# A change to a kernel

A Trainium2 kernel in Tile for eight cores. Each change is traced through the code before it is run; then its result is given, and at the end why.

## The inputs

From the reference program:

~~~python
D_MODEL = 2048
BATCH = 1
SEQ = 256
DEPTH = 1
N_META = 16
CHUNK = 64
MIX_WIDTH = D_MODEL
GLA_WIDTH = MIX_WIDTH // 2
POOL_WIDTH = MIX_WIDTH - GLA_WIDTH
GLA_HEADS = 4
GLA_DV = GLA_WIDTH // GLA_HEADS
GLA_DK = GLA_DV // 2
GLA_KW = GLA_HEADS * GLA_DK
GATE_RANK = 16
GATE_TAU = 16.0
POOL_WINDOWS = (2, 4, 8, 16)
POOL_GROUPS = len(POOL_WINDOWS)
POOL_GC = POOL_WIDTH // POOL_GROUPS
D_FF = 4 * D_MODEL
EPS = 1e-6
SPLIT_POINTS = (
    GLA_KW,
    2 * GLA_KW,
    2 * GLA_KW + GLA_WIDTH,
    2 * GLA_KW + 2 * GLA_WIDTH,
    2 * GLA_KW + 2 * GLA_WIDTH + GATE_RANK,
)
D_IN = 2 * GLA_KW + 2 * GLA_WIDTH + GATE_RANK + POOL_WIDTH
kernel_name = "hybrid_gla_multiscale_pool_meta"
_drawn_inputs = setup_float32
def setup_float32(seed: int = 0) -> dict:
    key = jax.random.key(0)
    ks = jax.random.split(key, 16)
    f32 = jnp.float32
    nrm = lambda k, shape, s: jax.random.normal(k, shape, f32) * s
    return {
        "x": nrm(ks[0], (BATCH, SEQ, D_MODEL), 1.0),
        "meta_tokens": nrm(ks[1], (N_META, D_MODEL), 1.0),
        "norm1_w": 1.0 + nrm(ks[2], (DEPTH, D_MODEL), 0.02),
        "w_in": nrm(ks[3], (DEPTH, D_MODEL, D_IN), D_MODEL ** -0.5),
        "gate_w2": nrm(ks[4], (DEPTH, GATE_RANK, GLA_KW), GATE_RANK ** -0.5),
        "gate_b": nrm(ks[5], (DEPTH, GLA_KW), 0.1),
        "gla_norm_w": 1.0 + nrm(ks[6], (DEPTH, GLA_DV), 0.02),
        "pool_w": nrm(ks[7], (DEPTH, POOL_GROUPS, POOL_GC, POOL_GC), POOL_GC ** -0.5),
        "pool_scale": 1.0 + nrm(ks[8], (DEPTH, POOL_WIDTH), 0.1),
        "w_out": nrm(ks[9], (DEPTH, MIX_WIDTH, D_MODEL), MIX_WIDTH ** -0.5),
        "norm2_w": 1.0 + nrm(ks[10], (DEPTH, D_MODEL), 0.02),
        "mlp_w1": nrm(ks[11], (DEPTH, D_MODEL, D_FF), D_MODEL ** -0.5),
        "mlp_w2": nrm(ks[12], (DEPTH, D_FF, D_MODEL), D_FF ** -0.5),
        "final_norm_w": 1.0 + nrm(ks[13], (D_MODEL,), 0.02),
    }
def setup_float32(seed=0):
    import zlib
    import numpy as np
    out = dict(_drawn_inputs(seed))
    spreads = {}
    factors = {'norm1_w': 3.012,
     'gate_b': 3.486,
     'gla_norm_w': 20.308,
     'norm2_w': 10.806,
     'final_norm_w': 21.343,
     'pool_scale': 3.202}
    for name, (base, spread) in spreads.items():
        noise = np.random.default_rng([zlib.crc32(name.encode()), seed]).standard_normal(out[name].shape)
        drawn = base * np.exp(spread * noise) if base else spread * noise
        out[name] = __import__('jax').numpy.asarray(drawn.astype(out[name].dtype))
    for name, factor in factors.items():
        out[name] = (out[name] * factor).astype(out[name].dtype)
    return out
def setup_inputs():
    return {k: jnp.asarray(v).astype(jnp.bfloat16) for k, v in setup_float32(0).items()}
~~~

## The kernel

This version passes the check below.

~~~python
import ml_dtypes
import numpy as np
from concourse import mybir, bass
F32 = mybir.dt.float32
BF = mybir.dt.bfloat16
I32 = mybir.dt.int32
ALU = mybir.AluOpType
ACTF = mybir.ActivationFunctionType
AX = mybir.AxisListType
GROUPS = [list(range(8))]
EPS = 1e-6
D = 2048
KT = 16
def input_shard_spec():
    ax = ("core_a", "core_b", "hbm")
    head = ("core_a", "core_b")
    return {
        "gate_w2": (None, None, head),
        "gate_b": (None, head),
        "gla_norm_w": (None, "hbm"),
        "pool_w": (None, head, "hbm", None),
        "pool_scale": (None, head),
        "w_out": (None, None, ax),
        "norm2_w": (None, ax),
        "mlp_w1": (None, None, ax),
        "mlp_w2": (None, ax, None),
        "final_norm_w": (ax,),
    }
def _tables():
    ident = np.eye(128, dtype=np.float32)
    causal = (np.arange(128)[:, None] <= np.arange(128)[None, :]).astype(np.float32)
    sel8 = np.zeros((128, 16), np.float32)
    for p in range(128):
        sel8[p, p // 8] = 1.0
    common = np.concatenate([ident, causal, sel8], axis=1)
    per = np.zeros((8, 128, 640), np.float32)
    for pid in range(8):
        w = (2, 4, 8, 16)[pid // 2]
        cur = np.zeros((128, 128), np.float32)
        prev = np.zeros((128, 128), np.float32)
        for t in range(128):
            for u in range(t - w + 1, t + 1):
                if u >= 0:
                    cur[u, t] += 1.0 / w
                else:
                    prev[128 + u, t] += 1.0 / w
            cur[t, t] -= 1.0
        half = pid // 4
        per[pid, :, 128 * half:128 * half + 128] = ident
        per[pid, :, 256:384] = cur
        per[pid, :, 384:512] = prev
        per[pid, 0:16, 512:640] = prev[112:128]
    return common.astype(ml_dtypes.bfloat16), per.astype(ml_dtypes.bfloat16)
def kernel(tc, ins, outs):
    nc = tc.nc
    x, meta, w_in = ins["x"], ins["meta_tokens"], ins["w_in"]
    out = outs[0]
    common_np, per_np = _tables()
    c_tab = nc.inline_tensor(common_np, name="common_table")
    p_tab = nc.inline_tensor(per_np, name="core_table")
    from contextlib import ExitStack
    with ExitStack() as es:
        W = es.enter_context(tc.sbuf_pool(name="w", bufs=1))
        psT = es.enter_context(tc.psum_pool(name="psT", bufs=4))
        psA = es.enter_context(tc.psum_pool(name="psA", bufs=4))
        def sb(shape, dt, name, tag=None):
            return W.tile(shape, dt, name=name, tag=tag or name)
        def pt(shape, dt, name):
            return psT.tile(shape, dt, name=name, tag="T")
        def pa(shape, name):
            return psA.tile(shape, F32, name=name, tag="A")
        NB = 4
        C0 = 192
        NR = [144, 128]
        COL = [0, 144]
        poolG = [sb([128, 8, 256], BF, f"poolG{b}") for b in range(2)]
        glaG = [sb([128, 8, 130], BF, f"glaG{b}") for b in range(2)]
        hG = [sb([128, 8, 258], BF, f"hG{b}") for b in range(2)]
        rG = [[sb([128, 8, 64], BF, f"rG{b}_{j}") for j in range(NB)] for b in range(2)]
        fG = [[sb([128, 8, C0], BF, f"fGa{b}"), sb([128, 8, 260 - C0], BF, f"fGb{b}")] for b in range(2)]
        pA = [sb([128, 8, NR[b]], BF, f"pA{b}") for b in range(2)]
        pB = [sb([128, 8, NR[b]], BF, f"pB{b}") for b in range(2)]
        rA = [sb([128, 8, NR[b]], BF, f"rA{b}") for b in range(2)]
        rB = [sb([128, 8, NR[b]], BF, f"rB{b}") for b in range(2)]
        shared = [t[:] for t in rA + rB + poolG + glaG + hG + rG[0] + rG[1] + fG[0] + fG[1]]
        cc = es.enter_context(tc.collective(replica_groups=GROUPS, shared_outs=shared, sems=22))
        es.enter_context(tc.manual_schedule())
        sems = list(cc.sems)
        def gather(dst, src):
            s = sems.pop()
            inc = cc.remote_dma_broadcast_einops(dst[:].bitcast(I32), src[:].bitcast(I32), remote_sem=s, repeat="R p f -> S p R f")
            cc.wait_inc(s, inc, acquire=[dst[:]])
        def a2a(dst, src):
            s = sems.pop()
            inc = cc.remote_dma_broadcast_einops(dst[:], src[:], remote_sem=s, rearrange="R p S c -> S p R c")
            cc.wait_inc(s, inc, acquire=[dst[:]])
        AHEAD = 3
        stream = []
        def paced(out_, in_):
            d = nc.sync.dma_start(out=out_, in_=in_)
            if len(stream) >= AHEAD:
                tc.add_manual_dep(d.ins, stream[-AHEAD].ins.name,
                                  mybir.DependencyInfo(mybir.DependencyClass.Sync, mybir.DependencyReason.DATA), reason="pace")
            stream.append(d)
        ctab = sb([128, 272], BF, "ctab")
        xb = [sb([128, D], BF, f"x{b}") for b in range(2)]
        xm = sb([16, D], BF, "xm")
        xm8 = sb([128, 256], BF, "xm8")
        n1r = sb([16, 128], BF, "n1r")
        wg = sb([128, KT, 16], BF, "wg")
        win = sb([128, KT, 512], BF, "win")
        gw2 = sb([16, 128], BF, "gw2")
        gbr = sb([1, 128], BF, "gbr")
        vecs = sb([5, 128], BF, "vecs")
        ptab = sb([128, 640], BF, "ptab")
        pw = sb([128, 256], BF, "pw")
        wv = w_in[0].rearrange("(k p) c -> p k c", p=128)
        nc.scalar.dma_start(out=ctab[:], in_=c_tab[:, :])
        nc.scalar.dma_start(out=n1r[:], in_=ins["norm1_w"][0, :].rearrange("(k p) -> k p", p=128))
        nc.scalar.dma_start(out=xm[:], in_=meta[:, :])
        nc.scalar.dma_start(out=xm8[:], in_=meta[:, :].rearrange("r (c f) -> (r c) f", f=256))
        nc.scalar.preload_act_table_set("natural_log_exp_and_others")
        for hf in range(2):
            nc.sync.dma_start(out=xb[0][:, hf * 1024:hf * 1024 + 1024], in_=x[0, 0:128, hf * 1024:hf * 1024 + 1024])
        pid = nc.sync.partition_id()
        col = pid * 512 + (pid + 2) // 8 * 16
        def load_win(k0, k1):
            nc.sync.dma_start(out=win[:, k0:k1, :], in_=wv[:, k0:k1, bass.ds(col, 512)])
        load_win(0, 4)
        nc.sync.dma_start(out=wg[:], in_=wv[:, :, 3072:3088])
        load_win(4, 9)
        nc.sync.dma_start(out=gw2[:], in_=ins["gate_w2"][0, :, :])
        nc.sync.dma_start(out=gbr[:], in_=ins["gate_b"][:, :])
        load_win(9, 14)
        load_win(14, 16)
        nc.sync.dma_start(out=xb[1][:], in_=x[0, 128:256, :])
        nc.sync.dma_start(out=ptab[:], in_=p_tab[bass.ds(pid, 1), :, :].rearrange("a p c -> p (a c)"))
        nc.sync.dma_start(out=pw[:], in_=ins["pool_w"][0, 0, :, :])
        nc.sync.dma_start(out=vecs[0:1, :], in_=ins["gla_norm_w"][:, :])
        nc.sync.dma_start(out=vecs[1:3, :], in_=ins["pool_scale"][0, :].rearrange("(a p) -> a p", p=128))
        nc.sync.dma_start(out=vecs[3:5, :], in_=ins["norm2_w"][0, :].rearrange("(a p) -> a p", p=128))
        wo = sb([128, 16, 256], BF, "wo")
        wov = ins["w_out"][0].rearrange("(k p) c -> p k c", p=128)
        xr = sb([128, 2, 256], BF, "xr")
        fnw = sb([128, 256], BF, "fnw")
        fnws = sb([128, 256], F32, "fnws")
        for k in (8, 12, 0, 4):
            paced(wo[:, k:k + 4], wov[:, k:k + 4])
        paced(xr[:], x[0].rearrange("(b p) c -> p b c", p=128)[:, :, bass.ds(pid * 256, 256)])
        w1 = [sb([128, KT, 256], BF, f"w1_{i}") for i in range(4)]
        w1v = ins["mlp_w1"][0].rearrange("(k p) c -> p k c", p=128)
        for i in range(4):
            for k in range(0, KT, 4):
                paced(w1[i][:, k:k + 4], w1v[:, k:k + 4, i * 256:(i + 1) * 256])
        w2 = [sb([128, 2, D], BF, f"w2_{i}") for i in range(2)]
        w2v = ins["mlp_w2"][0].rearrange("(m p) c -> p m c", p=128)
        def load_w2(i, dst):
            for m in range(2):
                for c in range(0, D, 1024):
                    paced(dst[:, m, c:c + 1024], w2v[:, 2 * i + m, c:c + 1024])
        for i in range(2):
            load_w2(i, w2[i])
        zero = sb([128, 256], BF, "zero")
        nc.gpsimd.memset(zero[:], 0.0)
        def warm(n):
            ps = pt([128, 256], F32, "warm")
            for _ in range(n):
                nc.tensor.matmul(ps[:], zero[:, 0:128], zero[:], start=True, stop=True)
        onesf = sb([128, 128], F32, "onesf")
        nc.gpsimd.memset(onesf[:], 1.0)
        onesb = sb([128, 144], BF, "onesb")
        nc.gpsimd.memset(onesb[:], 1.0)
        epsb = {}
        for n_ in (256, D):
            epsb[n_] = sb([128, 1], F32, f"eps{n_}")
            nc.gpsimd.memset(epsb[n_][:], n_ * EPS)
        sT = [sb([128, 128], BF, f"sT{b}") for b in range(2)]
        for b in range(2):
            nc.gpsimd.memset(sT[b][:], 0.0)
        ident = ctab[:, 0:128]
        identf = sb([128, 128], F32, "identf")
        causal = sb([128, 128], I32, "causal")
        sel8 = sb([128, 16], F32, "sel8")
        nc.gpsimd.tensor_copy(sel8[:], ctab[:, 256:272])
        nc.gpsimd.tensor_copy(identf[:], ident)
        nc.gpsimd.tensor_copy(causal[:], ctab[:, 128:256])
        mI = [ptab[:, 0:128], ptab[:, 128:256]]
        tcur, tprev, tprev16 = ptab[:, 256:384], ptab[:, 384:512], ptab[0:16, 512:640]
        def vec_cols(src, n, name, scale=1.0):
            ps = pt([128, 16], BF, "psvec")
            nc.tensor.transpose(ps[:, 0:n], src[0:n, :], ident[0:n, 0:n])
            t = sb([128, n], F32, name)
            nc.vector.tensor_scalar(out=t[:], in0=ps[:, 0:n], scalar1=scale, scalar2=None, op0=ALU.mult)
            return t
        xT = sb([128, KT, 272], BF, "xT")
        junk = sb([128, D], BF, "junk")
        R = sb([128, 272], F32, "R")
        dg = sb([128, 2, 128], F32, "dg")
        dgm = sb([16, 16], F32, "dgm")
        rstd = [sb([128, 1], F32, f"rstd{b}") for b in range(2)]
        rm = sb([16, 1], F32, "rm")
        def rsq(dst, src, n):
            nc.scalar.activation(dst, src, ACTF.Ln, bias=epsb[n][0:dst.shape[0], :])
            nc.scalar.activation(dst, dst, ACTF.Exp, scale=-0.5)
        def trans_x(b, half):
            ps = pt([128, 8, 128], BF, "psx")
            for k8 in range(8):
                k = half * 8 + k8
                nc.tensor.transpose(ps[:, k8, :], xb[b][:, k * 128:(k + 1) * 128], ident)
            return ps
        def evac_x(b, half, ps, act=False):
            c0 = 16 + 128 * b
            if act:
                for k8 in range(8):
                    nc.scalar.activation(xT[:, 8 * half + k8, c0:c0 + 128], ps[:, k8, :], ACTF.Copy, scale=n1[:, 8 * half + k8:8 * half + k8 + 1])
            else:
                nc.vector.tensor_tensor(out=xT[:, 8 * half:8 * half + 8, c0:c0 + 128], in0=ps[:],
                                        in1=n1[:, 8 * half:8 * half + 8].unsqueeze(2).to_broadcast([128, 8, 128]), op=ALU.mult)
        def stats(b):
            ss = sb([128, 1], F32, f"ss{b}")
            nc.scalar.activation(junk[:], xb[b][:], ACTF.Square, accum_out=ss[:])
            rsq(rstd[b][:], ss[:], D)
        def make_R(b):
            ps = pt([128, 144], F32, "psR")
            nc.vector.tensor_scalar(out=dg[:, b, :], in0=identf[:], scalar1=rstd[b][:], scalar2=None, op0=ALU.mult)
            if b == 0:
                nc.vector.tensor_scalar(out=dgm[:], in0=identf[0:16, 0:16], scalar1=rm[:], scalar2=None, op0=ALU.mult)
                nc.tensor.matmul(ps[:, 0:16], onesf[0:16, :], dgm[:], start=True, stop=True)
                nc.tensor.matmul(ps[:, 16:144], onesf[:], dg[:, 0, :], start=True, stop=True)
                nc.vector.tensor_copy(R[:, 0:144], ps[:])
            else:
                nc.tensor.matmul(ps[:, 0:128], onesf[:], dg[:, 1, :], start=True, stop=True)
                nc.vector.tensor_copy(R[:, 144:272], ps[:, 0:128])
        def proj_mm(ps, b, blk, k0, k1):
            n, c0 = NR[b], COL[b]
            for k in range(k0, k1):
                nc.tensor.matmul(ps[:], win[:, k, blk * 128:blk * 128 + 128], xT[:, k, c0:c0 + n], start=(k == 0), stop=(k == KT - 1))
        def send_proj(b, pss):
            n = NR[b]
            dA = pA[b][:].rearrange("p (i d) c -> p i d c", d=2)
            dB = pB[b][:].rearrange("p (d i) c -> p i d c", d=2)
            for dst in (dA, dB):
                for blk in range(4):
                    src = pss[blk][:].unsqueeze(1).to_broadcast([128, 2, n])
                    if blk % 2 == 0:
                        nc.scalar.copy(dst[:, blk], src)
                    else:
                        nc.vector.tensor_copy(dst[:, blk], src)
                if dst is dA:
                    a2a(rA[b], pA[b])
                else:
                    a2a(rB[b], pB[b])
        nat_m = sb([16, 256], BF, "nat_m")
        nat = [sb([128, 256], BF, f"nat{b}") for b in range(2)]
        def natural(b):
            o = NR[b] - 128
            for dst, r0, r1, rs in ([(nat_m, 0, 16, rm)] if b == 0 else []) + [(nat[b], o, o + 128, rstd[b])]:
                ps = pt([r1 - r0, 2, 128], F32, "psn")
                for vi in range(2):
                    for i in range(2):
                        nc.tensor.matmul(ps[:, vi, :], rB[b][:, 2 + 4 * vi + i, r0:r1], mI[i], start=(i == 0), stop=(i == 1))
                nc.scalar.activation(dst[:], ps[:].rearrange("p a c -> p (a c)"), ACTF.Copy, scale=rs[:])
        QS = 128.0 ** -0.5
        EQ = [sb([128, 128], F32, f"EQ{b}") for b in range(2)]
        EK = [sb([128, 128], F32, f"EK{b}") for b in range(2)]
        sc = [sb([128, 4], F32, f"sc{b}") for b in range(2)]
        Em = sb([128, 16], F32, "Em")
        gT = [sb([16, NR[b]], BF, f"gT{b}") for b in range(2)]
        def gate_proj(b):
            n = NR[b]
            psg = pt([16, 144], F32, "psg")
            for k in range(KT):
                nc.tensor.matmul(psg[:, 0:n], wg[:, k, :], xT[:, k, COL[b]:COL[b] + n], start=(k == 0), stop=(k == KT - 1))
            nc.vector.tensor_tensor(out=gT[b][:], in0=psg[:, 0:n], in1=R[0:16, COL[b]:COL[b] + n], op=ALU.mult)
        def gates(b):
            n = NR[b]
            o = n - 128
            pg = pt([128, 144], F32, "pg")
            nc.tensor.matmul(pg[:, 0:n], gw2[:], gT[b][:], start=True, stop=False)
            nc.tensor.matmul(pg[:, 0:n], gbr[:], onesb[0:1, 0:n], start=False, stop=True)
            ab = sb([128, n], F32, f"ab{b}")
            mn = sb([128, n], F32, f"mn{b}")
            nc.scalar.activation(ab[:], pg[:, 0:n], ACTF.Abs)
            nc.scalar.activation(ab[:], ab[:], ACTF.Exp, scale=-1.0)
            nc.scalar.activation(ab[:], ab[:], ACTF.Ln, bias=1.0)
            nc.vector.tensor_scalar(out=mn[:], in0=pg[:, 0:n], scalar1=0.0, scalar2=None, op0=ALU.min)
            G = sb([128, n], F32, f"G{b}")
            nc.vector.tensor_tensor_scan(out=G[:], data0=mn[:], data1=ab[:], initial=0.0, op0=ALU.add, op1=ALU.subtract)
            Gref = G[:, o + 63:o + 64]
            D_ = sb([128, 128], F32, f"D{b}")
            nc.vector.tensor_scalar(out=D_[:], in0=G[:, o:n], scalar1=Gref, scalar2=None, op0=ALU.subtract)
            E = sb([128, 2, 128], F32, f"E{b}")
            nc.scalar.activation(E[:, 1, :], D_[:], ACTF.Exp, scale=-1.0 / 16)
            nc.scalar.activation(E[:, 0, :], D_[:], ACTF.Exp, scale=1.0 / 16)
            c0 = 16 + 128 * b
            s = sc[b]
            if b == 0:
                G0 = G[:, 15:16]
                nc.vector.tensor_scalar(out=Em[:], in0=G[:, 0:16], scalar1=G0, scalar2=None, op0=ALU.subtract)
                nc.vector.tensor_tensor(out=s[:, 0:1], in0=Gref, in1=G0, op=ALU.subtract)
                nc.vector.tensor_tensor(out=s[:, 1:2], in0=G[:, n - 1:n], in1=Gref, op=ALU.subtract)
                nc.vector.tensor_tensor(out=s[:, 2:3], in0=G[:, n - 1:n], in1=G0, op=ALU.subtract)
                nc.scalar.activation(Em[:], Em[:], ACTF.Exp, scale=-1.0 / 16)
                nc.scalar.activation(s[:, 0:3], s[:, 0:3], ACTF.Exp, scale=1.0 / 16)
            else:
                nc.scalar.activation(s[:, 0:1], Gref, ACTF.Exp, scale=1.0 / 16)
            nc.vector.tensor_tensor(out=EK[b][:], in0=E[:, 1, :], in1=R[:, c0:c0 + 128], op=ALU.mult)
            nc.vector.scalar_tensor_tensor(out=EQ[b][:], in0=E[:, 0, :], scalar=QS, in1=R[:, c0:c0 + 128], op0=ALU.mult, op1=ALU.mult)
            if b == 0:
                nc.vector.tensor_tensor(out=Em[:], in0=Em[:], in1=R[:, 0:16], op=ALU.mult)
        ppay = [sb([128, 256], BF, f"ppay{b}") for b in range(2)]
        cv = [sb([128, 128], BF, f"cv{b}") for b in range(2)]
        def pool_conv(b):
            ps = pt([128, 128], F32, "psc")
            if b == 0:
                nc.tensor.matmul(ps[:], nat_m[:, 128:256], tprev16, start=True, stop=False)
            else:
                nc.tensor.matmul(ps[:], nat[0][:, 128:256], tprev, start=True, stop=False)
            nc.tensor.matmul(ps[:], nat[b][:, 128:256], tcur, start=False, stop=True)
            nc.vector.tensor_copy(cv[b][:], ps[:])
        def pool_mix(b):
            ps2 = pt([128, 2, 128], F32, "psp")
            for dh in range(2):
                nc.tensor.matmul(ps2[:, dh, :], pw[:, dh * 128:(dh + 1) * 128], cv[b][:], start=True, stop=True)
            for dh in range(2):
                nc.scalar.activation(ppay[b][:, dh * 128:(dh + 1) * 128], ps2[:, dh, :], ACTF.Copy, scale=vc[:, 1 + dh:2 + dh])
            gather(poolG[b], ppay[b])
        gpay = [sb([128, 130], BF, f"gpay{b}") for b in range(2)]
        S0 = sb([128, 128], F32, "S0")
        S1 = sb([128, 128], F32, "S1")
        ki = [sb([128, 128], BF, f"ki{b}") for b in range(2)]
        qd = [sb([128, 128], BF, f"qd{b}") for b in range(2)]
        Sb = [sb([128, 128], BF, f"Sb{b}") for b in range(2)]
        ke = sb([128, 16], BF, "ke")
        keT = sb([16, 128], BF, "keT")
        kn = sb([128, 128], BF, "kn")
        rr = [sb([128, 128], F32, f"rr{b}") for b in range(2)]
        er = [sb([128, 128], F32, f"er{b}") for b in range(2)]
        o2 = [sb([128, 128], BF, f"o2{b}") for b in range(2)]
        def gla_scores(b):
            o = NR[b] - 128
            nc.vector.tensor_tensor(out=ki[b][:], in0=rA[b][:, 1, o:o + 128], in1=EK[b][:], op=ALU.mult)
            nc.vector.tensor_tensor(out=qd[b][:], in0=rA[b][:, 0, o:o + 128], in1=EQ[b][:], op=ALU.mult)
            pss = pt([128, 128], F32, "pss")
            nc.tensor.matmul(pss[:], ki[b][:], qd[b][:], start=True, stop=True)
            nc.vector.copy_predicated(sT[b][:], causal[:], pss[:])
        def meta_keys():
            nc.vector.tensor_tensor(out=ke[:], in0=rA[0][:, 1, 0:16], in1=Em[:], op=ALU.mult)
            ps = pt([16, 128], BF, "pske")
            nc.tensor.transpose(ps[:], ke[:], ident)
            nc.vector.tensor_copy(keT[:], ps[:])
        def meta_state():
            ps0 = pt([128, 128], F32, "ps0")
            nc.tensor.matmul(ps0[:], keT[:], nat_m[:, 0:128], start=True, stop=True)
            nc.vector.tensor_scalar(out=Sb[0][:], in0=ps0[:], scalar1=sc[0][:, 0:1], scalar2=None, op0=ALU.mult)
            nc.vector.tensor_scalar(out=S0[:], in0=ps0[:], scalar1=sc[0][:, 2:3], scalar2=None, op0=ALU.mult)
        def gla_o(b):
            pso = pt([128, 128], F32, "pso")
            nc.tensor.matmul(pso[:], nat[b][:, 0:128], sT[b][:], start=True, stop=False)
            nc.tensor.matmul(pso[:], Sb[b][:], qd[b][:], start=False, stop=True)
            return pso
        def next_state():
            pskn = pt([128, 128], BF, "pskn")
            nc.tensor.transpose(pskn[:], ki[0][:], ident)
            nc.vector.tensor_copy(kn[:], pskn[:])
            psd = pt([128, 128], F32, "psd")
            nc.tensor.matmul(psd[:], kn[:], nat[0][:, 0:128], start=True, stop=True)
            nc.vector.scalar_tensor_tensor(out=S1[:], in0=psd[:], scalar=sc[0][:, 1:2], in1=S0[:], op0=ALU.mult, op1=ALU.add)
        def state_in():
            nc.vector.tensor_scalar(out=Sb[1][:], in0=S1[:], scalar1=sc[1][:, 0:1], scalar2=None, op0=ALU.mult)
        def gate_r(b):
            o = NR[b] - 128
            psr = pt([128, 128], F32, "psr")
            for i in range(2):
                nc.tensor.matmul(psr[:], mI[i], rB[b][:, 4 + i, o:o + 128], start=(i == 0), stop=(i == 1))
            c0 = 16 + 128 * b
            nc.vector.tensor_tensor(out=rr[b][:], in0=psr[:], in1=R[:, c0:c0 + 128], op=ALU.mult)
            nc.vector.tensor_scalar(out=er[b][:], in0=rr[b][:], scalar1=-80.0, scalar2=None, op0=ALU.max)
            nc.scalar.activation(er[b][:], er[b][:], ACTF.Exp, scale=-1.0)
            nc.vector.tensor_scalar(out=er[b][:], in0=er[b][:], scalar1=1.0, scalar2=None, op0=ALU.add)
            nc.vector.reciprocal(er[b][:], er[b][:])
            nc.vector.scalar_tensor_tensor(out=rr[b][:], in0=rr[b][:], scalar=glaw[:], in1=er[b][:], op0=ALU.mult, op1=ALU.mult)
        def gla_out(b, pso):
            nc.scalar.activation(o2[b][:], pso[:], ACTF.Square)
            nc.vector.tensor_tensor(out=gpay[b][:, 0:128], in0=pso[:], in1=rr[b][:], op=ALU.mult)
            pq = pt([128, 1], F32, "pq")
            nc.tensor.matmul(pq[:], o2[b][:], onesb[:, 0:1], start=True, stop=True)
            nc.vector.tensor_copy(gpay[b][:, 128:130].bitcast(F32), pq[:])
            gather(glaG[b], gpay[b])
        hres = [sb([128, 256], F32, f"hres{b}") for b in range(2)]
        hpay = [sb([128, 258], BF, f"hpay{b}") for b in range(2)]
        ysb = sb([128, 2, 4, 256], BF, "ysum")
        def wout_pool(b):
            pv = poolG[b][:].rearrange("p (g j) c -> p g j c", j=2)
            nc.vector.tensor_tensor(out=ysb[:, b], in0=pv[:, :, 0, :], in1=pv[:, :, 1, :], op=ALU.add)
            psp = pa([128, 256], "psp2")
            for i in range(8):
                g, dh = i // 2, i % 2
                nc.tensor.matmul(psp[:], ysb[:, b, g, dh * 128:(dh + 1) * 128], wo[:, 8 + i, :], start=(i == 0), stop=(i == 7))
            nc.vector.tensor_tensor(out=hres[b][:], in0=psp[:], in1=xr[:, b, :], op=ALU.add)
        def wout_gla(b):
            h = hres[b]
            ssg = glaG[b][:, :, 128:130].bitcast(F32).rearrange("p (h j) c -> p h (j c)", j=2)
            rh = sb([128, 4], F32, f"rh{b}")
            nc.vector.tensor_tensor(out=rh[:], in0=ssg[:, :, 0], in1=ssg[:, :, 1], op=ALU.add)
            rsq(rh[:], rh[:], 256)
            for hp in range(2):
                ph = pa([128, 2, 256], "ph")
                for h2 in range(2):
                    for j in range(2):
                        r = (hp * 2 + h2) * 2 + j
                        nc.tensor.matmul(ph[:, h2, :], glaG[b][:, r, 0:128], wo[:, r, :], start=(j == 0), stop=(j == 1))
                for h2 in range(2):
                    hd = hp * 2 + h2
                    nc.vector.scalar_tensor_tensor(out=h[:], in0=ph[:, h2, :], scalar=rh[:, hd:hd + 1], in1=h[:], op0=ALU.mult, op1=ALU.add)
            hb = sb([128, 256], BF, f"hb{b}")
            jk = sb([128, 256], BF, f"jk{b}")
            nc.scalar.activation(jk[:], h[:], ACTF.Square, accum_out=hpay[b][:, 256:258].bitcast(F32))
            nc.vector.tensor_copy(hb[:], h[:])
            ps = pt([128, 2, 128], BF, "pth")
            for ct in range(2):
                nc.tensor.transpose(ps[:, ct, :], hb[:, ct * 128:(ct + 1) * 128], ident)
            nc.vector.tensor_scalar(out=hpay[b][:, 0:128], in0=ps[:, 0, :], scalar1=vc[:, 3:4], scalar2=None, op0=ALU.mult)
            nc.scalar.activation(hpay[b][:, 128:256], ps[:, 1, :], ACTF.Copy, scale=vc[:, 4:5])
            gather(hG[b], hpay[b])
        aTb = sb([128, 2, 8, 128], BF, "aT")
        aT = [aTb[:, b] for b in range(2)]
        r2 = [sb([128, 1], F32, f"r2_{b}") for b in range(2)]
        def mlp1(b, mps):
            if 0 in mps:
                nc.vector.tensor_reduce(out=r2[b][:], in_=hG[b][:, :, 256:258].bitcast(F32).rearrange("p r c -> p (r c)"), axis=AX.X, op=ALU.add)
                nc.vector.tensor_scalar(out=r2[b][:], in0=r2[b][:], scalar1=1.0 / D, scalar2=EPS, op0=ALU.mult, op1=ALU.add)
                nc.vector.reciprocal(r2[b][:], r2[b][:])
            for mp in mps:
                ps = pa([128, 2, 128], "psu")
                for m2 in range(2):
                    for k in range(KT):
                        r, ct = k // 2, k % 2
                        nc.tensor.matmul(ps[:, m2, :], w1[mp][:, k, m2 * 128:(m2 + 1) * 128],
                                         hG[b][:, r, ct * 128:(ct + 1) * 128], start=(k == 0), stop=(k == KT - 1))
                up = sb([128, 2, 128], BF, f"up{b}_{mp}", tag=f"up{mp % 2}")
                nc.scalar.activation(up[:], ps[:], ACTF.Relu)
                nc.vector.tensor_tensor(out=aT[b][:, 2 * mp:2 * mp + 2, :], in0=up[:], in1=ps[:], op=ALU.mult)
        def w2r(m, j):
            return w2[m // 2][:, m % 2, :].rearrange("p (s j c) -> p s j c", s=8, j=NB)[:, :, j, :]
        def send_y(b, j, ps):
            pay = sb([128, 8, 64], BF, f"mp{b}_{j}")
            if j % 2 == 0:
                nc.scalar.activation(pay[:], ps[:], ACTF.Copy, scale=r2[b][:])
            else:
                nc.vector.tensor_scalar(out=pay[:], in0=ps[:], scalar1=r2[b][:], scalar2=None, op0=ALU.mult)
            a2a(rG[b][j], pay)
        def mlp2_stream(b):
            pss = [pa([128, 8, 64], "psm2") for _ in range(NB)]
            for m in range(8):
                for j in range(NB):
                    nc.tensor.matmul(pss[j][:], aT[b][:, m, :], w2r(m, j), start=(m == 0), stop=(m == 7))
            for j in range(NB):
                send_y(b, j, pss[j])
        def mlp2_piece(b, j):
            ps = pt([128, 8, 64], F32, "psm3")
            for m in range(8):
                nc.tensor.matmul(ps[:], aT[b][:, m, :], w2r(m, j), start=(m == 0), stop=(m == 7))
            send_y(b, j, ps)
        y = [sb([128, 256], F32, f"y{b}") for b in range(2)]
        fpay = [[sb([128, C0], BF, f"fpa{b}"), sb([128, 260 - C0], BF, f"fpb{b}")] for b in range(2)]
        psy = {}
        def sum_piece(b, j):
            if j == 0:
                psy[b] = pa([128, 256], "psy")
            for r in range(8):
                nc.tensor.matmul(psy[b][:, j * 64:(j + 1) * 64], ident, rG[b][j][:, r, :], start=(r == 0), stop=(r == 7))
        def send_f(b, part):
            c0, c1 = (0, C0) if part == 0 else (C0, 256)
            n = c1 - c0
            jk = sb([128, n], BF, f"jf{b}_{part}")
            nc.vector.tensor_tensor(out=y[b][:, c0:c1], in0=psy[b][:, c0:c1], in1=hres[b][:, c0:c1], op=ALU.add)
            nc.scalar.activation(jk[:], y[b][:, c0:c1], ACTF.Square,
                                 accum_out=fpay[b][1][:, 256 - C0 + 2 * part:256 - C0 + 2 * part + 2].bitcast(F32))
            nc.vector.tensor_tensor(out=fpay[b][part][:, 0:n], in0=y[b][:, c0:c1], in1=fnws[:, c0:c1], op=ALU.mult)
            gather(fG[b][part], fpay[b][part])
        def final(b):
            r3 = sb([128, 1], F32, f"r3_{b}")
            nc.vector.tensor_reduce(out=r3[:], in_=fG[b][1][:, :, 256 - C0:260 - C0].bitcast(F32), axis=AX.XY, op=ALU.add)
            rsq(r3[:], r3[:], D)
            ot = sb([128, 8, 256], BF, f"ot{b}", tag=f"x{b}")
            for half in range(2):
                r0, r1 = half * 4, half * 4 + 4
                nc.vector.tensor_scalar(out=ot[:, r0:r1, 0:C0], in0=fG[b][0][:, r0:r1, :], scalar1=r3[:], scalar2=None, op0=ALU.mult)
                nc.scalar.activation(ot[:, r0:r1, C0:256], fG[b][1][:, r0:r1, 0:256 - C0], ACTF.Copy, scale=r3[:])
                nc.sync.dma_start(out=out[0, b * 128:(b + 1) * 128, half * 1024:(half + 1) * 1024].rearrange("p (r c) -> p r c", c=256), in_=ot[:, r0:r1, :])
        warm(12)
        n1 = vec_cols(n1r, 16, "n1", D ** 0.5)
        t0 = trans_x(0, 0)
        stats(0)
        t1 = trans_x(0, 1)
        evac_x(0, 0, t0)
        ssm = sb([128, 1], F32, "ssm")
        nc.scalar.activation(junk[:, 0:256], xm8[:], ACTF.Square, accum_out=ssm[:])
        psm = pt([128, KT, 16], BF, "psm")
        for k in range(KT):
            nc.tensor.transpose(psm[:, k, :], xm[:, k * 128:(k + 1) * 128], ident[0:16, 0:16])
        nc.vector.tensor_tensor(out=xT[:, :, 0:16], in0=psm[:], in1=n1[:].unsqueeze(2).to_broadcast([128, KT, 16]), op=ALU.mult)
        evac_x(0, 1, t1)
        psz = pt([16, 1], F32, "psz")
        nc.tensor.matmul(psz[:], sel8[:], ssm[:], start=True, stop=True)
        rsq(rm[:], psz[:], D)
        make_R(0)
        warm(3)
        pp0 = [pa([128, 144], "pst") for _ in range(4)]
        def proj0(k0, k1):
            for k in range(k0, k1):
                for blk in range(4):
                    proj_mm(pp0[blk], 0, blk, k, k + 1)
        proj0(0, 4)
        gate_proj(0)
        proj0(4, 9)
        gates(0)
        proj0(9, 16)
        send_proj(0, pp0)
        t0 = trans_x(1, 0)
        t1 = trans_x(1, 1)
        stats(1)
        evac_x(1, 0, t0)
        gla_scores(0)
        meta_keys()
        vc = vec_cols(vecs, 5, "vc")
        glaw = sb([128, 1], F32, "glaw")
        nc.vector.tensor_scalar(out=glaw[:], in0=vc[:, 0:1], scalar1=16.0, scalar2=None, op0=ALU.mult)
        evac_x(1, 1, t1)
        natural(0)
        meta_state()
        pp1 = []
        for blk in range(4):
            pp1.append(pa([128, 128], "pst"))
        proj_mm(pp1[0], 1, 0, 0, KT)
        pool_conv(0)
        gate_r(0)
        pso0 = gla_o(0)
        pool_mix(0)
        gla_out(0, pso0)
        proj_mm(pp1[1], 1, 1, 0, KT)
        make_R(1)
        next_state()
        proj_mm(pp1[2], 1, 2, 0, KT)
        gate_proj(1)
        gates(1)
        proj_mm(pp1[3], 1, 3, 0, KT)
        send_proj(1, pp1)
        w2b = sb([128, 4, D], BF, "w2b", tag="win")
        for i in range(2):
            w2.append(w2b[:, 2 * i:2 * i + 2])
            load_w2(2 + i, w2[2 + i])
        paced(fnw[:], ins["final_norm_w"][:].partition_broadcast(128))
        state_in()
        wout_pool(0)
        wout_gla(0)
        gla_scores(1)
        natural(1)
        pool_conv(1)
        gate_r(1)
        pso1 = gla_o(1)
        pool_mix(1)
        gla_out(1, pso1)
        wout_pool(1)
        wout_gla(1)
        mlp1(0, [0, 1, 2, 3])
        mlp1(1, [0, 1, 2, 3])
        nc.vector.tensor_scalar(out=fnws[:], in0=fnw[:], scalar1=D ** 0.5, scalar2=None, op0=ALU.mult)
        mlp2_stream(0)
        mlp2_piece(1, 0)
        for j in range(4):
            sum_piece(0, j)
        send_f(0, 0)
        send_f(0, 1)
        mlp2_piece(1, 1)
        mlp2_piece(1, 2)
        sum_piece(1, 0)
        final(0)
        mlp2_piece(1, 3)
        sum_piece(1, 1)
        sum_piece(1, 2)
        send_f(1, 0)
        sum_piece(1, 3)
        send_f(1, 1)
        final(1)
~~~

## The check

Each version is built for the chip and then run in the instruction-level simulator with its race detector on. The run must end, and the outputs must be finite and agree with the reference within bounds. A version can fail by a data race, a semaphore race, a deadlock, NaN or inf, wrong values, a read of memory that it has not written, or a refusal by the build. The simulator fills memory that was never written with NaN and refuses most reads of bytes that still belong to an earlier tile. Tile gives a tile its slot at its first write; tiles of one tag take their slots in the order in which the code first writes them, while other ready work may be reordered; a deadlock over slots is found when the kernel is built.

## Change 1, to the kernel above

~~~diff
--- before.py
+++ after.py
@@ -96,8 +96,12 @@
             cc.wait_inc(s, inc, acquire=[dst[:]])
         AHEAD = 3
         stream = []
+        hold = []
         def paced(out_, in_):
             d = nc.sync.dma_start(out=out_, in_=in_)
+            if hold:
+                tc.add_manual_dep(d.ins, hold.pop().ins.name,
+                                  mybir.DependencyInfo(mybir.DependencyClass.Sync, mybir.DependencyReason.DATA), reason="exchange first")
             if len(stream) >= AHEAD:
                 tc.add_manual_dep(d.ins, stream[-AHEAD].ins.name,
                                   mybir.DependencyInfo(mybir.DependencyClass.Sync, mybir.DependencyReason.DATA), reason="pace")
@@ -127,8 +131,8 @@
         def load_win(k0, k1):
             nc.sync.dma_start(out=win[:, k0:k1, :], in_=wv[:, k0:k1, bass.ds(col, 512)])
         load_win(0, 4)
+        load_win(4, 9)
         nc.sync.dma_start(out=wg[:], in_=wv[:, :, 3072:3088])
-        load_win(4, 9)
         nc.sync.dma_start(out=gw2[:], in_=ins["gate_w2"][0, :, :])
         nc.sync.dma_start(out=gbr[:], in_=ins["gate_b"][:, :])
         load_win(9, 14)
@@ -144,24 +148,25 @@
         xr = sb([128, 2, 256], BF, "xr")
         fnw = sb([128, 256], BF, "fnw")
         fnws = sb([128, 256], F32, "fnws")
-        for k in (8, 12, 0, 4):
-            paced(wo[:, k:k + 4], wov[:, k:k + 4])
-        paced(xr[:], x[0].rearrange("(b p) c -> p b c", p=128)[:, :, bass.ds(pid * 256, 256)])
         w1 = [sb([128, KT, 256], BF, f"w1_{i}") for i in range(4)]
         w1v = ins["mlp_w1"][0].rearrange("(k p) c -> p k c", p=128)
-        for i in range(4):
-            for k in range(0, KT, 4):
-                paced(w1[i][:, k:k + 4], w1v[:, k:k + 4, i * 256:(i + 1) * 256])
         w2 = [sb([128, 2, D], BF, f"w2_{i}") for i in range(2)]
         w2v = ins["mlp_w2"][0].rearrange("(m p) c -> p m c", p=128)
         def load_w2(i, dst):
             for m in range(2):
                 for c in range(0, D, 1024):
                     paced(dst[:, m, c:c + 1024], w2v[:, 2 * i + m, c:c + 1024])
-        for i in range(2):
-            load_w2(i, w2[i])
+        def load_weights():
+            paced(xr[:], x[0].rearrange("(b p) c -> p b c", p=128)[:, :, bass.ds(pid * 256, 256)])
+            for k in (8, 12, 0, 4):
+                paced(wo[:, k:k + 4], wov[:, k:k + 4])
+            for i in range(4):
+                for k in range(0, KT, 4):
+                    paced(w1[i][:, k:k + 4], w1v[:, k:k + 4, i * 256:(i + 1) * 256])
+            for i in range(2):
+                load_w2(i, w2[i])
         zero = sb([128, 256], BF, "zero")
-        nc.gpsimd.memset(zero[:], 0.0)
+        nc.vector.memset(zero[:], 0.0)
         def warm(n):
             ps = pt([128, 256], F32, "warm")
             for _ in range(n):
@@ -208,9 +213,13 @@
                 k = half * 8 + k8
                 nc.tensor.transpose(ps[:, k8, :], xb[b][:, k * 128:(k + 1) * 128], ident)
             return ps
-        def evac_x(b, half, ps, act=False):
+        def evac_x(b, half, ps, act=False, q=None):
             c0 = 16 + 128 * b
-            if act:
+            if q is not None:
+                k0 = 8 * half + 4 * q
+                nc.vector.tensor_tensor(out=xT[:, k0:k0 + 4, c0:c0 + 128], in0=ps[:, 4 * q:4 * q + 4],
+                                        in1=n1[:, k0:k0 + 4].unsqueeze(2).to_broadcast([128, 4, 128]), op=ALU.mult)
+            elif act:
                 for k8 in range(8):
                     nc.scalar.activation(xT[:, 8 * half + k8, c0:c0 + 128], ps[:, k8, :], ACTF.Copy, scale=n1[:, 8 * half + k8:8 * half + k8 + 1])
             else:
@@ -234,22 +243,23 @@
         def proj_mm(ps, b, blk, k0, k1):
             n, c0 = NR[b], COL[b]
             for k in range(k0, k1):
-                nc.tensor.matmul(ps[:], win[:, k, blk * 128:blk * 128 + 128], xT[:, k, c0:c0 + n], start=(k == 0), stop=(k == KT - 1))
+                nc.tensor.matmul(ps, win[:, k, blk * 128:blk * 128 + 128], xT[:, k, c0:c0 + n], start=(k == 0), stop=(k == KT - 1))
         def send_proj(b, pss):
             n = NR[b]
             dA = pA[b][:].rearrange("p (i d) c -> p i d c", d=2)
             dB = pB[b][:].rearrange("p (d i) c -> p i d c", d=2)
             for dst in (dA, dB):
                 for blk in range(4):
-                    src = pss[blk][:].unsqueeze(1).to_broadcast([128, 2, n])
+                    src = pss[blk].unsqueeze(1).to_broadcast([128, 2, n])
                     if blk % 2 == 0:
                         nc.scalar.copy(dst[:, blk], src)
                     else:
-                        nc.vector.tensor_copy(dst[:, blk], src)
+                        last = nc.vector.tensor_copy(dst[:, blk], src)
                 if dst is dA:
                     a2a(rA[b], pA[b])
                 else:
                     a2a(rB[b], pB[b])
+            return last
         nat_m = sb([16, 256], BF, "nat_m")
         nat = [sb([128, 256], BF, f"nat{b}") for b in range(2)]
         def natural(b):
@@ -259,7 +269,10 @@
                 for vi in range(2):
                     for i in range(2):
                         nc.tensor.matmul(ps[:, vi, :], rB[b][:, 2 + 4 * vi + i, r0:r1], mI[i], start=(i == 0), stop=(i == 1))
-                nc.scalar.activation(dst[:], ps[:].rearrange("p a c -> p (a c)"), ACTF.Copy, scale=rs[:])
+                if dst is nat_m:
+                    nc.vector.tensor_scalar(out=dst[:], in0=ps[:].rearrange("p a c -> p (a c)"), scalar1=rs[:], scalar2=None, op0=ALU.mult)
+                else:
+                    nc.scalar.activation(dst[:], ps[:].rearrange("p a c -> p (a c)"), ACTF.Copy, scale=rs[:])
         QS = 128.0 ** -0.5
         EQ = [sb([128, 128], F32, f"EQ{b}") for b in range(2)]
         EK = [sb([128, 128], F32, f"EK{b}") for b in range(2)]
@@ -375,10 +388,11 @@
                 nc.tensor.matmul(psr[:], mI[i], rB[b][:, 4 + i, o:o + 128], start=(i == 0), stop=(i == 1))
             c0 = 16 + 128 * b
             nc.vector.tensor_tensor(out=rr[b][:], in0=psr[:], in1=R[:, c0:c0 + 128], op=ALU.mult)
-            nc.vector.tensor_scalar(out=er[b][:], in0=rr[b][:], scalar1=-80.0, scalar2=None, op0=ALU.max)
+            nc.scalar.activation(er[b][:], rr[b][:], ACTF.Abs)
             nc.scalar.activation(er[b][:], er[b][:], ACTF.Exp, scale=-1.0)
-            nc.vector.tensor_scalar(out=er[b][:], in0=er[b][:], scalar1=1.0, scalar2=None, op0=ALU.add)
-            nc.vector.reciprocal(er[b][:], er[b][:])
+            nc.scalar.activation(er[b][:], er[b][:], ACTF.Ln, bias=1.0)
+            nc.vector.scalar_tensor_tensor(out=er[b][:], in0=rr[b][:], scalar=0.0, in1=er[b][:], op0=ALU.min, op1=ALU.subtract)
+            nc.scalar.activation(er[b][:], er[b][:], ACTF.Exp)
             nc.vector.scalar_tensor_tensor(out=rr[b][:], in0=rr[b][:], scalar=glaw[:], in1=er[b][:], op0=ALU.mult, op1=ALU.mult)
         def gla_out(b, pso):
             nc.scalar.activation(o2[b][:], pso[:], ACTF.Square)
@@ -404,6 +418,8 @@
             rh = sb([128, 4], F32, f"rh{b}")
             nc.vector.tensor_tensor(out=rh[:], in0=ssg[:, :, 0], in1=ssg[:, :, 1], op=ALU.add)
             rsq(rh[:], rh[:], 256)
+            hb = sb([128, 256], BF, f"hb{b}")
+            jk = sb([128, 256], BF, f"jk{b}")
             for hp in range(2):
                 ph = pa([128, 2, 256], "ph")
                 for h2 in range(2):
@@ -412,17 +428,15 @@
                         nc.tensor.matmul(ph[:, h2, :], glaG[b][:, r, 0:128], wo[:, r, :], start=(j == 0), stop=(j == 1))
                 for h2 in range(2):
                     hd = hp * 2 + h2
-                    nc.vector.scalar_tensor_tensor(out=h[:], in0=ph[:, h2, :], scalar=rh[:, hd:hd + 1], in1=h[:], op0=ALU.mult, op1=ALU.add)
-            hb = sb([128, 256], BF, f"hb{b}")
-            jk = sb([128, 256], BF, f"jk{b}")
-            nc.scalar.activation(jk[:], h[:], ACTF.Square, accum_out=hpay[b][:, 256:258].bitcast(F32))
-            nc.vector.tensor_copy(hb[:], h[:])
+                    nc.vector.scalar_tensor_tensor(out=h[:] if hd < 3 else hb[:], in0=ph[:, h2, :], scalar=rh[:, hd:hd + 1], in1=h[:], op0=ALU.mult, op1=ALU.add)
+            nc.scalar.activation(jk[:], hb[:], ACTF.Square, accum_out=hpay[b][:, 256:258].bitcast(F32))
             ps = pt([128, 2, 128], BF, "pth")
             for ct in range(2):
                 nc.tensor.transpose(ps[:, ct, :], hb[:, ct * 128:(ct + 1) * 128], ident)
             nc.vector.tensor_scalar(out=hpay[b][:, 0:128], in0=ps[:, 0, :], scalar1=vc[:, 3:4], scalar2=None, op0=ALU.mult)
             nc.scalar.activation(hpay[b][:, 128:256], ps[:, 1, :], ACTF.Copy, scale=vc[:, 4:5])
             gather(hG[b], hpay[b])
+            nc.vector.scalar_tensor_tensor(out=h[:], in0=ph[:, 1, :], scalar=rh[:, 3:4], in1=h[:], op0=ALU.mult, op1=ALU.add)
         aTb = sb([128, 2, 8, 128], BF, "aT")
         aT = [aTb[:, b] for b in range(2)]
         r2 = [sb([128, 1], F32, f"r2_{b}") for b in range(2)]
@@ -489,72 +503,76 @@
                 nc.vector.tensor_scalar(out=ot[:, r0:r1, 0:C0], in0=fG[b][0][:, r0:r1, :], scalar1=r3[:], scalar2=None, op0=ALU.mult)
                 nc.scalar.activation(ot[:, r0:r1, C0:256], fG[b][1][:, r0:r1, 0:256 - C0], ACTF.Copy, scale=r3[:])
                 nc.sync.dma_start(out=out[0, b * 128:(b + 1) * 128, half * 1024:(half + 1) * 1024].rearrange("p (r c) -> p r c", c=256), in_=ot[:, r0:r1, :])
-        warm(12)
+        warm(13)
+        t0 = trans_x(0, 0)
         n1 = vec_cols(n1r, 16, "n1", D ** 0.5)
-        t0 = trans_x(0, 0)
-        stats(0)
         t1 = trans_x(0, 1)
         evac_x(0, 0, t0)
-        ssm = sb([128, 1], F32, "ssm")
-        nc.scalar.activation(junk[:, 0:256], xm8[:], ACTF.Square, accum_out=ssm[:])
+        evac_x(0, 1, t1, act=True)
         psm = pt([128, KT, 16], BF, "psm")
         for k in range(KT):
             nc.tensor.transpose(psm[:, k, :], xm[:, k * 128:(k + 1) * 128], ident[0:16, 0:16])
         nc.vector.tensor_tensor(out=xT[:, :, 0:16], in0=psm[:], in1=n1[:].unsqueeze(2).to_broadcast([128, KT, 16]), op=ALU.mult)
-        evac_x(0, 1, t1)
-        psz = pt([16, 1], F32, "psz")
-        nc.tensor.matmul(psz[:], sel8[:], ssm[:], start=True, stop=True)
-        rsq(rm[:], psz[:], D)
-        make_R(0)
-        warm(3)
-        pp0 = [pa([128, 144], "pst") for _ in range(4)]
+        warm(4)
+        ssm = sb([128, 1], F32, "ssm")
+        nc.scalar.activation(junk[:, 0:256], xm8[:], ACTF.Square, accum_out=ssm[:])
+        pp0 = [pa([128, 144], "pst")[:] for _ in range(4)]
         def proj0(k0, k1):
             for k in range(k0, k1):
                 for blk in range(4):
                     proj_mm(pp0[blk], 0, blk, k, k + 1)
+        psz = pt([16, 1], F32, "psz")
+        nc.tensor.matmul(psz[:], sel8[:], ssm[:], start=True, stop=True)
         proj0(0, 4)
+        rsq(rm[:], psz[:], D)
+        stats(0)
+        proj0(4, 9)
+        make_R(0)
         gate_proj(0)
-        proj0(4, 9)
+        proj0(9, 11)
         gates(0)
-        proj0(9, 16)
-        send_proj(0, pp0)
+        proj0(11, 16)
+        hold.append(send_proj(0, pp0))
+        load_weights()
         t0 = trans_x(1, 0)
         t1 = trans_x(1, 1)
-        stats(1)
-        evac_x(1, 0, t0)
-        gla_scores(0)
-        meta_keys()
+        evac_x(1, 1, t1, act=True)
+        evac_x(1, 0, t0, q=0)
         vc = vec_cols(vecs, 5, "vc")
         glaw = sb([128, 1], F32, "glaw")
         nc.vector.tensor_scalar(out=glaw[:], in0=vc[:, 0:1], scalar1=16.0, scalar2=None, op0=ALU.mult)
-        evac_x(1, 1, t1)
+        gla_scores(0)
+        meta_keys()
+        pp1t = pa([128, 4, 128], "pst")
+        pp1 = [pp1t[:, blk] for blk in range(4)]
+        evac_x(1, 0, t0, q=1)
         natural(0)
+        psr0 = gate_r(0)
         meta_state()
-        pp1 = []
-        for blk in range(4):
-            pp1.append(pa([128, 128], "pst"))
-        proj_mm(pp1[0], 1, 0, 0, KT)
+        proj_mm(pp1[0], 1, 0, 0, 8)
+        pso0 = gla_o(0)
         pool_conv(0)
-        gate_r(0)
-        pso0 = gla_o(0)
+        proj_mm(pp1[0], 1, 0, 8, 12)
         pool_mix(0)
         gla_out(0, pso0)
+        proj_mm(pp1[0], 1, 0, 12, 16)
+        stats(1)
         proj_mm(pp1[1], 1, 1, 0, KT)
-        make_R(1)
         next_state()
         proj_mm(pp1[2], 1, 2, 0, KT)
+        make_R(1)
+        wout_pool(0)
+        proj_mm(pp1[3], 1, 3, 0, KT)
+        wout_gla(0)
+        send_proj(1, pp1)
         gate_proj(1)
         gates(1)
-        proj_mm(pp1[3], 1, 3, 0, KT)
-        send_proj(1, pp1)
         w2b = sb([128, 4, D], BF, "w2b", tag="win")
         for i in range(2):
             w2.append(w2b[:, 2 * i:2 * i + 2])
             load_w2(2 + i, w2[2 + i])
         paced(fnw[:], ins["final_norm_w"][:].partition_broadcast(128))
         state_in()
-        wout_pool(0)
-        wout_gla(0)
         gla_scores(1)
         natural(1)
         pool_conv(1)
@@ -562,9 +580,11 @@
         pso1 = gla_o(1)
         pool_mix(1)
         gla_out(1, pso1)
+        mlp1(0, [0])
         wout_pool(1)
+        mlp1(0, [1])
         wout_gla(1)
-        mlp1(0, [0, 1, 2, 3])
+        mlp1(0, [2, 3])
         mlp1(1, [0, 1, 2, 3])
         nc.vector.tensor_scalar(out=fnws[:], in0=fnw[:], scalar1=D ** 0.5, scalar2=None, op0=ALU.mult)
         mlp2_stream(0)
~~~

### Trace

1. Hunks in order.
- `hold` and `paced`: one extra Sync edge on the first paced DMA.
- `load_win(4, 9)` swaps with the `wg` load on the SP queue.
- `load_weights()`: `xr`, `wo`, `w1`, `w2[0:2]` are now loaded when it is called, `xr` first.
- `zero` is memset on Vector.
- `evac_x` gains `q` (four k-tiles).
- `proj_mm` and `send_proj` take APs; `send_proj` returns `last`.
- `natural`: `nat_m` is evacuated on Vector.
- `gate_r`: sigmoid through Abs, Exp, Ln, min, Exp.
- `wout_gla`: the fourth head goes to `hb` first, then to `h` after the gather.
- Main sequence: psT tiles reordered; the four `pp1` tiles become one `pp1t` [128,4,128]; `stats`, `make_R`, `wout_*(0)`, `send_proj(1)`, `gates(1)` and `mlp1(0, ...)` move.

2. `hold`. `hold.append(send_proj(0, pp0))` stores the last Vector copy: `dst` is dB, blk=3. The first `paced` call is the `xr` load; it pops that item, so later calls see an empty list. Could the SP queue block something the copy needs? The copy needs all of `win`, `xb[0]`, `wg`, `gw2` and `gbr`, all issued on SP before `load_weights()`. `ptab`, `pw`, `vecs` and `xb[1]` are also ahead. No cycle. Pacing starts at `len(stream) >= 3`, as before.

3. Names written before they are read. `wo`, `xr`, `w1` are first read in `wout_pool(0)`, `wout_gla(0)` and `mlp1`, all after `load_weights()`. `w2` has two entries before two more are appended. `pid` is taken before the call. `n1` is assigned before the first `evac_x`. `vc` and `glaw` are made before `gate_r(0)` and `pool_mix(0)`. `psr0` receives None and is not used.

4. psT at the start, four slots. First writes: warm, t0, psvec, t1 fill all four. `psm` takes the slot of warm, whose accessors are only the 13 earlier matmuls. The second warm needs psvec or t0: psvec is read by the `n1` op, t0 by `evac_x(0, 0, t0)`, and neither waits for later PE work. `psz` takes another of those. psR, psg and pg follow, with t1 freed by eight ACT copies. Each needed release lies earlier on every queue.

5. Is `xT` complete for block 0? k 0..7 come from Vector, k 8..15 from ACT, columns 0:16 from `psm`. All are written before `proj0(0, 4)` in the code, so the tracked RAW edges exist. The ACT form uses `scale=n1[:, k:k+1]`, an fp32 [128,1] operand, and writes SBUF: legal.

6. `rm` and `rstd[0]`. ACT order: eight copies, Square into `ssm`, then `rsq(rm)`, then `stats(0)`. `psz` needs `ssm`, which does not wait for PE beyond t1. `make_R(0)` comes after both statistics; `gate_proj(0)` and `gates(0)` read R after it. `junk` is only overwritten. The `pp0` groups are interleaved over k but hold one bank each, so each k=0 start clears only its own group's bits.

7. Block 1 evacuation. q=0: k0=0, `ps[:, 0:4]`, xT 0..3. q=1: k0=4, `ps[:, 4:8]`, xT 4..7. ACT covers 8..15. Full, columns 144:272. t0 stays live through psvec, pss and pske: t0, t1, psvec, pss fill four, and pske takes t1's or psvec's slot. t1 is freed on ACT before anything that waits for pske; psvec is freed by `vc` on Vector. The two `psn` tiles need at most psvec's and pss's slots, released by ops before `natural(0)`. No slot cycle.

8. `natural` on Vector: in0 is PSUM fp32 with 16 partitions, scalar1 is `rm` [16,1], out is SBUF bf16; one PSUM tensor input. `meta_state` and `pool_conv(0)` read `nat_m` afterwards.

9. Does `pp1t` break accumulation? 4·128·4 = 2048 B, exactly one bank. pp1[0] runs k 0..7, 8..11, 12..15; between the pieces PE writes pso, psc, psp and pq, all in psT banks. pp1[1] starts with k=0 only after pp1[0] finished. The Trainium skill's PSUM page says `first_mm` clears bits over the bank and leaves the data, so the finished quarters survive. Groups 2 and 3 likewise come one after another; at most one is open at a time.

10. Is there a collision in `send_proj(1)`? ACT reads pp1[0] and pp1[2] while Vector reads pp1[1] and pp1[3], now in one bank. The skill says even read against read collides. Tile's bank-overlap tracking serializes any same-bank pair of two engines within a tensor, and `pp1t` is one tensor. The passing `pth` tile, read by Vector at `ps[:, 0, :]` and ACT at `ps[:, 1, :]`, relies on the same edge. This costs time, not correctness.

11. psA slots. Four `pp0`, freed by `send_proj(0)`. Then `pp1t`, psp2, ph, ph: four live at most while `pp1t` waits for `send_proj(1, pp1)`. So `wout_gla(0)` needs no release of `pp1t`. The second ph is held until the late `h` update, whose inputs are ready; the next psu can take psp2's slot. Later psu, psp2, psu, ph, ph rotate through slots whose readers are all earlier.

12. Middle section. psr, ps0, pso, psc, psp, pq: pso stays live until `gla_out(0)`; psr is freed by the `rr` product, ps0 by Sb/S0, psc by `cv`. There is space for psp and pq. `stats(1)` precedes `make_R(1)`, which precedes `gates(1)`, `natural(1)` and `gate_r(1)`.

13. `gate_r` values: min(r,0) − ln(1+exp(−|r|)) is ln sigmoid(r). r=0 gives −0.693, hence 0.5; r=−80 gives −80, a tiny positive exp. No overflow. Exp, Ln and Abs are already used together in `gates`. The `er` output equals its in1 exactly, so there is no partial overlap.

14. `wout_gla`: hd 0..2 update `h`; hd=3 writes `hb = ph[:,1]*rh3 + h`, leaving `h` with three heads. After the loop `ph` is the hp=1 tile, so `ph[:, 1, :]` with `rh[:, 3:4]` is head 3 and is added once. `send_f` reads `hres` later. The square sum now comes from bf16 `hb`, relative rounding about 2⁻⁹ per element, averaged over 2048. Negligible.

15. Exchanges and SP. Waits still number 4+2+2+2+8+4 = 22, equal to `sems=22`; the same order holds on every core. PE waits for `poolG[0]` and `glaG[0]` before pp1[3], but their sends depend on `pool_mix(0)` and `gla_out(0)`, earlier. The `w2b` loads wait for the last `win` read, pp1[3], which needs only `xr`/`wo`, earlier on SP. `mlp1(0,[0])` needs `hG[0]`, sent before `send_proj(1)`. `r2[0]` is computed in that first call only. The engine that issues remote sends is not visible; with these dependencies any in-order placement stays acyclic.

16. Weighing. No race, slot cycle or wrong operand was found. The riskiest access is the two-engine read of the single `pp1t` bank, closed by Tile's same-bank serialization in one tensor, with the bank sharing closed by `start=(k == 0)` on strictly sequential groups. The forecast is a pass.

Verdict before the run: it passes the check (chance of passing: 87 in 100).

### Result

The version passed the check.

## Why change 1 passed

A near version deadlocked:

~~~text
concourse.bass_interp.DeadlockException: Deadlock detected!
Tile ph_681 (needed by I-682, InstMatmult from kernel.py::428) is waiting for a slot of tag 'A' of pool 'psA' (bufs=4); all of that tag's slots are held by pst_534, pst_535, pst_536, pst_537.
If the tiles on a line above must be live at the same time, raise bufs= for their tag or give some of them another tag.
Core 0, ins I-683, InstMatmult from kernel.py::428 deadlocked waiting for instruction I-682, InstMatmult from kernel.py::428 to start in instruction I-683
Core 0, ins I-684, InstMatmult from kernel.py::428 deadlocked waiting for instruction I-683, InstMatmult from kernel.py::428 to start in instruction I-684
[cut]
~~~

From that version to this one:

~~~diff
--- before.py
+++ after.py
@@ -244,5 +244,5 @@
             n, c0 = NR[b], COL[b]
             for k in range(k0, k1):
-                nc.tensor.matmul(ps[:], win[:, k, blk * 128:blk * 128 + 128], xT[:, k, c0:c0 + n], start=(k == 0), stop=(k == KT - 1))
+                nc.tensor.matmul(ps, win[:, k, blk * 128:blk * 128 + 128], xT[:, k, c0:c0 + n], start=(k == 0), stop=(k == KT - 1))
         def send_proj(b, pss):
             n = NR[b]
@@ -251,5 +251,5 @@
             for dst in (dA, dB):
                 for blk in range(4):
-                    src = pss[blk][:].unsqueeze(1).to_broadcast([128, 2, n])
+                    src = pss[blk].unsqueeze(1).to_broadcast([128, 2, n])
                     if blk % 2 == 0:
                         nc.scalar.copy(dst[:, blk], src)
@@ -517,5 +517,5 @@
         ssm = sb([128, 1], F32, "ssm")
         nc.scalar.activation(junk[:, 0:256], xm8[:], ACTF.Square, accum_out=ssm[:])
-        pp0 = [pa([128, 144], "pst") for _ in range(4)]
+        pp0 = [pa([128, 144], "pst")[:] for _ in range(4)]
         def proj0(k0, k1):
             for k in range(k0, k1):
@@ -544,5 +544,6 @@
         gla_scores(0)
         meta_keys()
-        pp1 = [pa([128, 128], "pst") for blk in range(4)]
+        pp1t = pa([128, 4, 128], "pst")
+        pp1 = [pp1t[:, blk] for blk in range(4)]
         evac_x(1, 0, t0, q=1)
         natural(0)
~~~

The tightest place is the `psA` pool (`bufs=4`, tag "A"). The change moves `wout_pool(0)` and `wout_gla(0)` ahead of `send_proj(1, pp1)`, so block 1's projection results are still unread in PSUM when `psp2` and the two `ph` tiles need slots.

What keeps it right is `pp1t = pa([128, 4, 128], "pst")`: 4·128·4 = 2048 bytes, one bank and one slot. Once `send_proj(0, pp0)` has released the `pp0` tiles, `pp1t`, `psp2`, `ph`, `ph` fit in the four slots without any release among themselves.

In the near version `pp1 = [pa([128, 128], "pst") for blk in range(4)]` takes four slots. Their only readers stand in `send_proj(1, pp1)`, after `wout_gla(0)`. The message says `ph_681` waits for tag 'A' while `pst_534` to `pst_537` hold every slot. Those are the four `pp1` tiles: only `pp0` and `pp1` use the name `pst`, and the `pp0` tiles must give up their slots before the `pp1` tiles, which PE writes ahead of `ph`, can be written. The first PE matmul into `ph` (I-682) cannot start, I-683 and I-684 queue behind it, and the copies that would free the slots follow in program order. That `psp2` was placed and `ph` was not fits `psp2` going in before the last `pst`, likely.

Sharing the bank is safe because each group's `start=(k == 0)` clears written-bits, not data (a PSUM skill page rule), and the four groups run one after another.

The trace in hindsight. The forecast was right. Step 11 decided it: `pp1t`, psp2, ph, ph are four live tiles; step 9 adds that the shared bank keeps its sums.

Step 10 holds, its comparison with `pth` included: that tile is one tensor in one bank, read by Vector and by ACT. Step 15 recounts: 4 a2a of projections, 2 `poolG`, 2 `glaG`, 2 `hG`, 8 `rG`, 4 `fG` make 22, as stated. One clause of step 15 is false: "PE waits for `poolG[0]` and `glaG[0]` before pp1[3]". Only `wout_pool(0)`, which reads `poolG[0]`, stands before `proj_mm(pp1[3], 1, 3, 0, KT)`; `wout_gla(0)`, which reads `glaG[0]`, stands after it. Its next sentence is also loose: the `pp1[3]` matmuls stand behind those of `wout_pool(0)`, which need `wo` and `poolG[0]`, while `xr` is read only by Vector. Both sends still come earlier, so the conclusion stands.

Step 15 left open the engine that issues sends and rested on the dependencies, under which it took any in-order placement as acyclic. The pass settles the doubts about slots and waits in the simulator; the two-engine reads of one bank on the chip rest on Tile's same-bank serialization, not on this run.

To carry over. When consumers of a PSUM tag are moved ahead of the evacuation of earlier tiles of that tag, count the live tiles against `bufs`. When groups are packed into one bank to fit, check that each group finishes before the next one starts.
